# A change to a kernel

A Trainium2 kernel in Tile. Each change is traced through the code before it is run; then its result is given, and at the end why.

## The inputs

From the reference program:

~~~python
D_MODEL = 1024
BATCH = 1
SEQ = 512
DEPTH = 2
GRID_W = 64
CTX_LEN = 256
N_MIXERS = 3
HEAD_DIM = 64
ROPE_BASE = 10000.0
ROPE_PAIRS_PER_AXIS = HEAD_DIM // 4
Q_BLOCK = 128
NORM_EPS = 1e-6
NEG_INF = -1e30
DIFF_HEADS = D_MODEL // (2 * HEAD_DIM)
NA_HEADS = D_MODEL // HEAD_DIM
NA_KH_MAX = 8
NA_KW = 16
SWA_HEADS = D_MODEL // HEAD_DIM
SWA_KV_HEADS = SWA_HEADS // 4
SWA_WINDOW = 128
D_FF = 2816
CONV_W = 3
N_LAYERS_A = (DEPTH + N_MIXERS - 1) // N_MIXERS
N_LAYERS_B = (DEPTH + N_MIXERS - 2) // N_MIXERS
N_LAYERS_C = (DEPTH + N_MIXERS - 3) // N_MIXERS
DEPTH_2 = 1
CHUNK = 64
F_TINY = 1e-30
DN_HEADS = 4
DN_DK = 128
DN_DV = 128
DN_QK = DN_HEADS * DN_DK
DN_V = DN_HEADS * DN_DV
CONV_K = 3
HG_HEADS = 4
HG_DK = 128
HG_DV = 128
HG_K = HG_HEADS * HG_DK
HG_V = HG_HEADS * HG_DV
N_GROUPS = 4
EXPERTS_PER_GROUP = 8
N_EXPERTS = N_GROUPS * EXPERTS_PER_GROUP
TOP_K_IN_GROUP = 2
D_EXPERT = D_MODEL // 2
MOE_BLOCK = 128
N_IN = sum(IN_SIZES)
F32 = jnp.float32
def setup_inputs(seed=0):
    out = dict(first_inputs(seed))
    for name, value in second_inputs(seed + 1).items():
        if name != "x":
            out[name + "_2"] = value
    return out
def setup_inputs(seed=0):
    import zlib
    import numpy as np
    out = dict(_drawn_inputs(seed))
    spreads = {}
    factors = {'ffn_conv_b': 2.927,
     'ctx_2': 6.583,
     'c_ctx_2': 8.0,
     'b_ada_2': 2.958,
     'g_mix_2': 7.435,
     'g_ffn_2': 4.584,
     'g_final_2': 7.38,
     'dn_norm_g_2': 8.0,
     'hg_norm_g_2': 8.0,
     'b_router_grp_2': 37.717,
     'b_router_exp_2': 43.872}
    for name, (base, spread) in spreads.items():
        noise = np.random.default_rng([zlib.crc32(name.encode()), seed]).standard_normal(out[name].shape)
        drawn = base * np.exp(spread * noise) if base else spread * noise
        out[name] = jnp.asarray(drawn.astype(out[name].dtype))
    for name, factor in factors.items():
        out[name] = (out[name] * factor).astype(out[name].dtype)
    return out
~~~

## The kernel

This version passes the check below. Parts that the changes do not touch are left out, as marked.

~~~python
import math
from contextlib import ExitStack
import numpy as np
import concourse.bass as bass
import concourse.tile as tile
from concourse import mybir
F32 = mybir.dt.float32
FR = mybir.dt.float32r
I32 = mybir.dt.int32
OP = mybir.AluOpType
AF = mybir.ActivationFunctionType
AX = mybir.AxisListType
PSUM = bass.MemoryType.PSUM
P = 128
D = 1024
S = 512
C = 256
T = S + C
KD = D // P
DFF = 2816
NPAIR = DFF // P
EPS = 1e-6
LAM_INIT = 0.8 - 0.6 * math.exp(0.0)
class Pack:
    def __init__(self):
        self.off, self.parts, self.n = {}, [], 0
    def add(self, name, a):
        a = np.asarray(a)
        assert a.shape[0] == P and a.ndim == 2, (name, a.shape)
        self.off[name] = (self.n, a.shape[1])
        self.parts.append(a)
        self.n += a.shape[1]
def cols(v):
    v = np.asarray(v).reshape(-1)
    return v.reshape(-1, P).T
def kchunks(w, groups):
    k = w.shape[0] // P
    out = []
    for g in groups:
        sub = w[:, g] if not isinstance(g, slice) else w[:, g]
        out.append(sub.reshape(k, P, -1).transpose(1, 0, 2).reshape(P, -1))
    return np.stack(out)
def vchunks(w, c0):
    out = [rchunks(w[:, c0 + p * 256:c0 + (p + 1) * 256], 4, 256) for p in range(4)]
    return np.concatenate(out)
def rchunks(w, rows, ncol):
    k, n = w.shape[0] // P, w.shape[1]
    out = []
    for r in range(0, k, rows):
        for c in range(0, n, ncol):
            sub = w[r * P:(r + rows) * P, c:c + ncol]
            out.append(sub.reshape(rows, P, ncol).transpose(1, 0, 2).reshape(P, -1))
    return np.stack(out)
def rope_const():
    t = np.arange(S)
    row = (t // 64).astype(np.float32)
    col = (t % 64).astype(np.float32)
    inv = (np.float32(10000.0) ** (-np.arange(16, dtype=np.float32) / np.float32(16))).astype(np.float32)
    cs = np.zeros((P, 2, S), np.float32)
    for p in range(P):
        d = p % 64
        ang = (row if d < 32 else col) * inv[d % 16]
        cs[p, 0] = np.cos(ang)
        cs[p, 1] = np.sin(ang) * (-1.0 if d % 32 < 16 else 1.0)
    return cs.reshape(P, 2 * S)
# ... lines 66 to 72 left out
        st = np.clip(c - 8, 0, 48)
# ... lines 74 to 78 left out
    return np.concatenate(out, axis=2)
# ... lines 80 to 132 left out
NHD = 4
W_QKV, W_BA, W_HQ, W_HF, W_HI, W_Z, W_HZ, W_G = 0, 12, 13, 17, 25, 29, 33, 37
def win_chunks(w):
    sl = lambda c: w[:, c:c + P]
    g = [sl(j * 512 + h * P) for h in range(4) for j in range(3)]
    ba = np.zeros((w.shape[0], P), w.dtype)
    ba[:, :16] = w[:, 2048:2064]
    g.append(ba)
    for base, n in ((2064, 4), (2576, 8), (3600, 4), (1536, 4), (4112, 4), (4624, 16)):
        g += [sl(base + j * P) for j in range(n)]
    return np.concatenate([kchunks(x, [slice(0, P)]) for x in g])
def rows(v):
    return np.repeat(np.asarray(v).reshape(1, -1), P, axis=0)
# ... lines 146 to 169 left out
        lo = (r[:, None] // (2 * s) == r[None, :] // (2 * s)) & (r[:, None] // s > r[None, :] // s)
# ... lines 171 to 181 left out
NE = 32
BIG = 1 << 20
# ... lines 184 to 198 left out
PW = 0.8
def run(g):
    for _ in g:
        pass
# ... lines 203 to 229 left out
def fin(g):
    while True:
        try:
            next(g)
        except StopIteration as e:
            return e.value
def chain(*gs):
    for g in gs:
        yield from g
class Kern:
    def __init__(self, ctx, tc, I, off):
        self.ctx, self.tc, self.nc, self.I, self.off = ctx, tc, tc.nc, I, off
# ... lines 242 to 244 left out
        self.const = ctx.enter_context(tc.tile_pool(name="const", bufs=1))
        self.sm = ctx.enter_context(tc.tile_pool(name="sm", bufs=4))
        self.dram = ctx.enter_context(tc.tile_pool(name="dram", bufs=1, space=bass.MemoryType.DRAM))
# ... lines 248 to 254 left out
        self.ident = self.tl(self.const, [P, P], F32, "ident")
# ... lines 256 to 260 left out
    def tl(self, pool, shape, dt, tag, bufs=None):
        self.uid += 1
        return pool.tile(shape, dt, name=f"{tag}_{self.uid}", tag=tag, bufs=bufs)
    SETS = {AF.Exp: "natural_log_exp_and_others", AF.Ln: "natural_log_exp_and_others",
            AF.Silu: "silu_and_others", AF.Sigmoid: "sigmoid_and_others"}
    def act(self, out, in_, func, **kw):
        nc = self.nc
        want = self.SETS.get(func)
        if want is not None and want != self.cur_set:
            pre = nc.scalar.preload_act_table_set(want).ins
            for n in self.set_users:
                self.nosync(pre, n)
            self.cur_set, self.set_ins, self.set_users = want, pre.name, []
        r = nc.scalar.activation(out, in_, func, **kw)
        if want is not None:
            self.nosync(r.ins, self.set_ins)
            self.set_users.append(r.ins.name)
        return r
    def nosync(self, ins, name):
        self.tc.add_manual_dep(ins, name, mybir.DependencyInfo(
            mybir.DependencyClass.NoSync, mybir.DependencyReason.DATA), reason="order")
    def psum(self, nmm):
        self.pst.close()
        self.nmm = nmm
        self.ps = self.pools(self.pst, f"ps{nmm}", space=PSUM)
    def mm(self):
        return self.tl(self.ps, [P, 512], F32, "mm", self.nmm)
    def big(self):
        return self.tl(self.ps, [P, 1024], F32, "big", 2)
    def v(self, name, j=0, n=None):
        o, w = self.off[name]
        return self.vecs[:, o + j:o + j + (w - j if n is None else n)]
    def pools(self, stack, name, **kw):
        return stack.enter_context(self.tc.tile_pool(name=name, bufs=1, reuse_waits="tile", **kw))
    def load_raw(self, src):
        raw = self.tl(self.wp, [P, 1024], F32, "wraw", 2)[:, :src.shape[-1]]
        self.nc.sync.dma_start(out=raw, in_=src)
        return raw
    def load_w(self, src):
        raw = self.load_raw(src)
        n = src.shape[-1]
        hi = self.tl(self.wp, [P, 1024], FR, "whi", 3)[:, :n]
        lo = self.tl(self.wp, [P, 1024], FR, "wlo", 3)[:, :n]
        self.nc.scalar.activation(hi, raw, AF.Copy)
        self.nc.gpsimd.tensor_tensor(lo, raw, hi.bitcast(F32), op=OP.subtract)
        return hi, lo
    def mm3(self, w, kc, outs, first=True, last=True):
        for _ in self.g_mm3(w, kc, outs, first, last):
            pass
    def g_mm3(self, w, kc, outs, first=True, last=True):
        nc = self.nc
        whi, wlo = w
        nk = len(outs[0][1])
        for k in range(nk):
            sl = kc(k)
            for ps, xs in outs:
                nc.tensor.matmul(ps, whi[:, sl], xs[k][0], start=(first and k == 0), stop=False)
                nc.tensor.matmul(ps, whi[:, sl], xs[k][1], start=False, stop=False)
            for ps, xs in outs:
                nc.tensor.matmul(ps, wlo[:, sl], xs[k][0], start=False, stop=(last and k == nk - 1))
            yield sum(3 * ps.shape[-1] for ps, xs in outs)
    def ada_cond(self, names):
        cc = self.tl(self.const, [P, KD, 32], F32, f"cc{names[0]}")
        self.nc.vector.memset(cc, 0.0)
        for j, n in enumerate(names):
            self.act(cc[:, :, j], self.v(n), AF.Silu)
        return cc
    def ada_begin(self, cc, l, base):
        mod = self.tl(self.const, [P, 48, 2], F32, f"mod{l}")
        return dict(cc=cc, mod=mod, bias=f"ada_b{l}", base=base)
# ... lines 331 to 347 left out
        nc.vector.tensor_tensor(A["mod"][:, 4 * c:4 * c + 4, :],
                                pt[:, :P].rearrange("p (j r) -> p j r", j=4)[:, :, 0:2],
                                b.unsqueeze(2).to_broadcast([P, 4, 2]), op=OP.add)
    def norm_scale(self, mod, sc_idx, gain, which, tag):
        t = self.tl(self.const, [P, KD], F32, tag)
        self.nc.vector.scalar_tensor_tensor(t, mod[:, sc_idx * 8:sc_idx * 8 + 8, which], 1.0, gain,
                                            op0=OP.add, op1=OP.mult)
        return t
    def rstd_of(self, pool, ps, n, inv, tag="rstd"):
        nc = self.nc
        r = self.tl(pool, [P, n if tag == "orstd" else 512], F32, tag, 2)
        self.act(r[:, :n], ps[:, :n], AF.Ln, bias=self.epsb, scale=inv)
        self.act(r[:, :n], r[:, :n], AF.Exp, scale=-0.5)
        return r[:, :n]
    def sumsq(self, pool, src, n):
# ... lines 363 to 377 left out
        return self.rstd_of(pool, ps, n, 1.0 / D)
    def norm_T(self, pool, src, n, scale, shift, hhi, hlo, cm=False):
        nc = self.nc
        r = self.sumsq(pool, src, n)
        for k in range(KD):
# ... lines 383 to 391 left out
            nc.vector.tensor_tensor(hlo[:, k, :n], u, hhi[:, k, :n].bitcast(F32), op=OP.subtract)
    def split(self, hi, lo, src, eng=None):
        nc = self.nc
        nc.scalar.activation(hi, src, AF.Copy)
        (eng or nc.vector).tensor_tensor(lo, src, hi.bitcast(F32), op=OP.subtract)
    def diff_attn(self, hx, hc, xload, mod, extra):
        nc, I = self.nc, self.I
        st = ExitStack()
# ... lines 400 to 418 left out
        V = {}
# ... lines 420 to 517 left out
        QK = {}
        def proj(h):
            yield from proj_qk(h)
            if h % 2 == 0:
                yield from proj_v(h // 2)
# ... lines 523 to 551 left out
    def win_attn(self, hx, hc, xT, mod, filler=None):
        nc, I = self.nc, self.I
        st = ExitStack()
# ... lines 555 to 557 left out
        V, QK, AT = {}, {}, {}
# ... lines 559 to 643 left out
        def proj(t):
            yield from proj_qk(t)
            if t % 2 == 0:
                yield from proj_v(t // 2)
        def attn(t):
            for half in range(2):
                for j in range(2):
                    yield from soft(t, half, j)
                yield from av(t, half)
# ... lines 653 to 667 left out
    def ffn(self, l, hx, hc, xT, cT, mod, extra):
        nc, I = self.nc, self.I
        st = ExitStack()
        fp = self.pools(st, f"ffn{l}")
        streams = [(hx, S, 0)] + ([(hc, C, S)] if hc is not None else [])
        TT = sum(x[1] for x in streams)
        hk = [[(h[0][:, k, :], h[1][:, k, :]) for k in range(KD)] for h, n, o in streams]
        G = 4
# ... lines 676 to 716 left out
        for c0 in range(0, NPAIR, G):
            F = []
# ... lines 719 to 722 left out
        st.close()
    def norm_block(self, l, xT, cT, mod, gain, sci, shi, ctx=True, cm=False):
        st = ExitStack()
        np_ = self.pools(st, f"norm{l}_{sci}")
# ... lines 727 to 738 left out
    def load_xc(self, pool, cpool):
        xT = self.tl(pool, [P, KD, S], F32, "xT", 1)
        cT = self.tl(cpool, [P, KD, C], F32, "cT", 1)
        for g in range(4):
            self.nc.sync.dma_start(out=xT[:, 2 * g:2 * g + 2], in_=self.I["xT"][:, 2 * g:2 * g + 2])
        for g in range(2):
            self.nc.sync.dma_start(out=cT[:, 4 * g:4 * g + 4], in_=self.I["cT"][:, 4 * g:4 * g + 4])
        return xT, cT
    def wtile(self, idx, hk, n):
        w = self.load_w(self.I["w_in"][idx])
        ps = self.mm()
        yield from self.g_mm3(w, lambda k: slice(k * P, (k + 1) * P), [(ps[:, :n], hk)])
        return ps
# ... lines 752 to 775 left out
    def hg_consts(self, pool):
        self.mres = self.tl(pool, [P, 4, P], F32, "mres", 1)
        self.nc.vector.memset(self.mres, 1.0)
        self.nc.vector.memset(self.mres[:, :, 0:1], 0.0)
# ... lines 780 to 782 left out
        def pv(ps):
            return ps[:, :n].rearrange("p (r c) -> p c r", c=64) if x else ps[:, :n]
        def ov(t):
            return t.rearrange("p (c r) -> p c r", r=8) if x else t
# ... lines 787 to 801 left out
        tp = self.mm()
# ... lines 803 to 807 left out
    def hg_main(self, ap, R, S, o_hg=None):
# ... lines 809 to 813 left out
        K, lf = [], []
# ... lines 815 to 860 left out
        if x:
# ... lines 862 to 873 left out
            for i, s in enumerate((64, 32, 16, 8, 4, 2, 1)):
                nb = n // (2 * s)
                D = self.tl(ap, [P, 4, n // 2], F32, "hD", 1)
# ... lines 877 to 889 left out
                E = self.tl(ap, [P, 4, n // 2], F32, "hE", 2)
# ... lines 891 to 920 left out
        st = [S[0], S[1]]
# ... lines 922 to 958 left out
    def dn_proj(self, ap, h, hk, n, x, R):
        nc = self.nc
        for j, nm in enumerate("qkv"):
            if nm == "q" and not x:
                continue
            ps = yield from self.wtile(W_QKV + h * 3 + j, hk, n)
            c = self.tl(ap, [P, n], F32, "d" + nm, self.dn_bufs)
            tap = [self.v(f"dc{t}{nm}", h, 1) for t in range(3)]
            nc.scalar.activation(c, ps[:, :n], AF.Copy, scale=tap[1])
            nc.vector.scalar_tensor_tensor(c[:, 1:], ps[:, :n - 1], tap[0], c[:, 1:], op0=OP.mult, op1=OP.add)
            nc.vector.scalar_tensor_tensor(c[:, :n - 1], ps[:, 1:n], tap[2], c[:, :n - 1], op0=OP.mult, op1=OP.add)
            R[nm, h] = c
    def dn_ba(self, ap, hk, n, G):
# ... lines 972 to 976 left out
        tp = self.mm()
# ... lines 978 to 981 left out
        TG = self.tl(ap, [P, nt, 16], F32, "dTG", 1)
# ... lines 983 to 989 left out
        self.act(e, e, AF.Exp, scale=-1.0)
# ... lines 991 to 1012 left out
        tp = self.mm()
# ... lines 1014 to 1019 left out
    def row(self, ps, gT, r):
        g = slice(r % 4 * 32, r % 4 * 32 + 32)
        self.nc.tensor.matmul(ps, self.sel[g, r // 4], gT[g], start=True, stop=True)
    def dn_pre(self, ap, hs, n, x, R, G, B):
# ... lines 1024 to 1026 left out
        M = nh * 2 * nt
# ... lines 1028 to 1059 left out
        AT = self.tl(ap, [P, M, P], F32, "dAT", 1)
        for hi, h in enumerate(hs):
# ... lines 1062 to 1097 left out
        T = self.tl(ap, [P, M, P], F32, "dT", 1)
        TT = self.tl(ap, [P, M, P], F32, "dTT", 1)
        L = T[:, :half]
        nc.vector.transpose(L.rearrange("p m c -> p (m c)"), AT[:, :half].rearrange("p m c -> p (m c)"))
        NP = 4 * M
# ... lines 1103 to 1135 left out
        bc = lambda m: m.unsqueeze(1).to_broadcast([P, nt, P])
        grp = [(hi, h, d, slice(d * half + hi * nt, d * half + (hi + 1) * nt)) for hi, h in enumerate(hs)
               for d in range(2)]
        def mm4(lhs, rhs):
            ps = self.mm()
            for t in range(nt):
                nc.tensor.matmul(ps[:, t * P:(t + 1) * P], lhs[:, t], rhs[:, t], start=True, stop=True)
            return c3(ps[:, :n])
        for hi, h, d, m in grp:
# ... lines 1145 to 1153 left out
        for hi, h, d, m in grp:
# ... lines 1155 to 1173 left out
    def dn_scan(self, ap, hs, n, x, G, B, S, o_dn=None):
        nc = self.nc
        nt = n // P
        st = {(h, d): (S[h, d] if x else None) for h in hs for d in range(2)}
# ... lines 1178 to 1228 left out
    def ctx_states(self, mod, SD, SH):
        nc, I = self.nc, self.I
        st = ExitStack()
# ... lines 1232 to 1245 left out
        R, G, B = {}, {}, {}
# ... lines 1247 to 1249 left out
        def hg(h):
            Q = {}
            yield from self.hg_proj(ap, h, hk, C, False, Q)
            yield from self.hg_main(ap, Q, [None, None, SH[h, 0], SH[h, 1]])
        def dn():
            yield from self.dn_pre(ap, list(range(4)), C, False, R, G, B)
            yield from self.dn_scan(ap, list(range(4)), C, False, G, B, SD)
# ... lines 1257 to 1260 left out
        st = ExitStack()
# ... lines 1262 to 1278 left out
    def mixer(self, hx, SD, SH, mpool):
        nc, I = self.nc, self.I
        hk = [(hx[0][:, k, :], hx[1][:, k, :]) for k in range(KD)]
        st = ExitStack()
# ... lines 1283 to 1285 left out
        G = {}
        run(self.dn_ba(op, hk, S, G))
        s1 = ExitStack()
# ... lines 1289 to 1292 left out
        Q = [dict() for _ in range(4)]
# ... lines 1294 to 1297 left out
        s1.close()
        s1 = ExitStack()
        ap = self.pools(s1, "dnx")
        self.dn_bufs, self.dn_tb, self.dn_t = 2, 4, 6
        R, B = {}, {}
        def zt(base, o, pool):
            for h in range(4):
                ps = yield from self.wtile(base + h, hk, S)
                s = self.tl(pool, [P, S], F32, "dt", self.dn_t)
                self.act(s, ps, AF.Sigmoid)
                nc.vector.tensor_tensor(s, ps, s, op=OP.mult)
                nc.gpsimd.tensor_tensor(o[:, h], o[:, h], s, op=OP.mult)
# ... lines 1310 to 1313 left out
            def dn():
                yield from self.dn_pre(ap, hs, S, True, R, G, B)
                yield from self.dn_scan(ap, hs, S, True, G, B, SD, o_dn)
            merge(dn(), zt(W_HZ, o_hg, ap) if p == 0 else None, 1.0)
        run(zt(W_Z, o_dn, ap))
        s1.close()
        ap = self.pools(st, "mrg")
        ys = []
        for o, nm in ((o_dn, "yd"), (o_hg, "yh")):
            hi, lo = (self.tl(ap, [P, 4, S], FR, f"{nm}{j}", 1) for j in range(2))
            for h in range(4):
                self.split(hi[:, h], lo[:, h], o[:, h])
            ys.append([(hi[:, k], lo[:, k]) for k in range(4)])
        mp = mpool()
        m = [self.tl(mp, [P, KD, S], FR, f"m{j}", 1) for j in range(2)]
        for d in range(KD):
            acc = None
            for j, nm in enumerate(("dn", "hg")):
                pg = fin(self.wtile(W_G + j * 8 + d, hk, S))
                sg = self.tl(ap, [P, S], F32, f"sg{j}", 2 - j)
                self.act(sg, pg, AF.Sigmoid)
                wb = self.load_w(I["w_" + nm][d])
                pb = self.mm()
                self.mm3(wb, lambda k: slice(k * P, (k + 1) * P), [(pb, ys[j])])
                nc.vector.tensor_tensor(sg, sg, pb, op=OP.mult)
                if j == 0:
                    acc = sg
            nc.gpsimd.tensor_tensor(acc, acc, sg, op=OP.add)
            self.split(m[0][:, d], m[1][:, d], acc)
        st.close()
        return m
    def row_bcast(self, pool, tag, col):
        nc = self.nc
        o = self.tl(pool, [P, D], F32, tag, 1)
        for hf in range(2):
            dg = self.tl(pool, [P, 4, P], F32, "diag", 2)
            for j in range(4):
                nc.gpsimd.tensor_scalar(dg[:, j], self.ident, col(4 * hf + j), 0.0, op0=OP.mult, op1=OP.add)
            ps = self.mm()
            nc.tensor.matmul(ps, self.ones, dg.rearrange("p a b -> p (a b)"), start=True, stop=True)
            nc.scalar.activation(o[:, hf * 512:(hf + 1) * 512], ps, AF.Copy)
        return o
    def moe_begin(self, ctx, mod):
        nc, I = self.nc, self.I
        cp = self.mc = self.pools(ctx, "moec", side="right")
        gs = self.norm_scale(mod, 4, self.v("g_ffn_2"), 0, "gs2")
        mcol = lambda i: (lambda k: mod[:, i * 8 + k, 0:1])
        self.bc = {"g1": self.row_bcast(cp, "bg1", mcol(2)), "gs": self.row_bcast(cp, "bgs", lambda k: gs[:, k:k + 1]),
                   "sh": self.row_bcast(cp, "bsh", mcol(3)), "g2": self.row_bcast(cp, "bg2", mcol(5)),
                   "gf": self.row_bcast(cp, "bgf", lambda k: self.v("g_final_2", k, 1))}
        self.wrt = self.tl(cp, [P, KD, P], F32, "wrt", 1)
        nc.sync.dma_start(out=self.wrt, in_=I["w_rt"].rearrange("p (k n) -> p k n", k=KD))
        self.brt = self.tl(cp, [P, 40], F32, "brt", 1)
        nc.sync.dma_start(out=self.brt, in_=I["b_rt"])
        io = self.tl(cp, [P, 32], I32, "io32i", 1)
        nc.gpsimd.iota(io, [[1, 32]], base=0, channel_multiplier=0)
        self.io32 = self.tl(cp, [P, 32], F32, "io32", 1)
        nc.vector.tensor_copy(self.io32, io)
        self.ust = self.tl(cp, [P, P], F32, "ust", 1)
        nc.vector.tensor_tensor(self.ust, self.cst[:, 2], self.ident, op=OP.subtract)
        self.rec = self.tl(cp, [P, 4, 2, 4], I32, "rec", 1)
        nc.gpsimd.iota(self.rec[:, :, :, 0], [[P, 4], [0, 2]], base=0, channel_multiplier=1)
        nc.gpsimd.iota(self.rec[:, :, :, 1], [[2 * P, 4], [1, 2]], base=0, channel_multiplier=2)
        nc.gpsimd.iota(self.rec[:, :, :, 3], [[0, 4], [0, 2]], base=0, channel_multiplier=0)
        self.tab = self.tl(self.dram, [P * NE, 4], I32, "tab", 1)
        ini = self.tl(cp, [P, NE, 4], I32, "tabi", 1)
        nc.gpsimd.iota(ini, [[4, NE], [1, 4]], base=BIG, channel_multiplier=4 * NE)
        nc.sync.dma_start(out=self.tab.rearrange("(r e) w -> r e w", e=NE), in_=ini)
        self.tabi = ini
        self.hrow = self.tl(self.dram, [S, D], F32, "hrow", 1)
        self.yrow = self.tl(self.dram, [2 * S, D], F32, "yrow", 1)
        self.OH = self.tl(cp, [P, 4, 2, NE], F32, "OH", 1)
        self.RK = self.tl(cp, [P, 4, 2], F32, "RK", 1)
    def out_and_route(self, xp, ap, m, fbt):
        nc, I = self.nc, self.I
        W = []
        for k in range(KD):
            raw = self.tl(ap, [P, D], F32, "woraw", 2)
            nc.sync.dma_start(out=raw, in_=I["w_out"][k])
            hi = self.tl(ap, [P, D], FR, "wohi", KD)
            lo = self.tl(ap, [P, D], FR, "wolo", KD)
            nc.scalar.activation(hi, raw, AF.Copy)
            (nc.vector if k % 2 else nc.gpsimd).tensor_tensor(lo, raw, hi.bitcast(F32), op=OP.subtract)
            W.append((hi, lo))
        self.xt = self.tl(xp, [P, 4, D], F32, "xt", 1)
        cum = None
        for t in range(4):
# ... lines 1401 to 1404 left out
            ssq = self.tl(ap, [P, 2], F32, "ssq", 2)
            for hf in range(2):
                n = slice(hf * 512, (hf + 1) * 512)
                ps = self.mm()
                for k in range(KD):
# ... lines 1410 to 1412 left out
                nc.vector.tensor_tensor(x[:, n], ps, self.bc["g1"][:, n], op=OP.mult)
# ... lines 1414 to 1424 left out
                nc.vector.scalar_tensor_tensor(h[:, n], x[:, n], r, self.bc["gs"][:, n], op0=OP.mult, op1=OP.mult)
                nc.vector.tensor_tensor(h[:, n], h[:, n], self.bc["sh"][:, n], op=OP.add)
# ... lines 1427 to 1461 left out
            nc.vector.tensor_tensor(gs, tp2[:, 0:1], tp2[:, 1:2], op=OP.add)
            nc.vector.reciprocal(gs, gs)
            nc.vector.tensor_scalar(tp2, tp2, den[:, 0:1], gs, op0=OP.mult, op1=OP.mult)
            nc.vector.tensor_copy(self.rec[:, t, :, 2].bitcast(F32), tp2)
            oh = self.OH[:, t]
            for j in range(2):
                nc.vector.tensor_scalar(oh[:, j], self.io32, ef[:, j:j + 1], None, op0=OP.is_equal)
            both = sm("both", 32)
            nc.vector.tensor_tensor(both, oh[:, 0], oh[:, 1], op=OP.add)
# ... lines 1471 to 1482 left out
            for j in range(2):
                nc.vector.tensor_tensor(mx, oh[:, j], pr[:, :32], op=OP.mult)
                nc.vector.tensor_reduce(rk[:, j:j + 1], mx, axis=AX.X, op=OP.add)
            sf, si = sm("sf", 2), self.tl(ap, [P, 2], I32, "si", 4)
            nc.vector.scalar_tensor_tensor(sf, rk, 32.0, ef, op0=OP.mult, op1=OP.add)
            nc.vector.tensor_copy(si, sf)
            for j in range(2):
                nc.gpsimd.indirect_dma_start(
                    out=self.tab, out_offset=bass.IndirectOffsetOnAxis(ap=si[:, j:j + 1], axis=0),
                    in_=self.rec[:, t, j], in_offset=None, bounds_check=P * NE - 1, oob_is_err=False)
        pc = self.mm()
        nc.tensor.matmul(pc[:, :32], self.ones, cum, start=True, stop=True)
# ... lines 1495 to 1497 left out
        nc.vector.tensor_scalar(ov[:, :32], self.cnt, -128.0, 0.0, op0=OP.add, op1=OP.max)
        nc.vector.tensor_reduce(ov[:, 32:], ov[:, :32], axis=AX.X, op=OP.add)
        self.ovi = self.tl(self.mc, [P, 1], I32, "ovi", 1)
        nc.vector.tensor_copy(self.ovi, ov[:, 32:])
    def split_w(self, pool, raw, i):
        nc = self.nc
        r = raw[:, i * 1024:(i + 1) * 1024]
        hi = self.tl(pool, [P, 1024], FR, "ehi", self.ehi_bufs)
        lo = self.tl(pool, [P, 1024], FR, "elo", self.ehi_bufs)
        nc.scalar.activation(hi, r, AF.Copy)
        self.nsp += 1
        if self.nsp % 3:
            nc.vector.tensor_tensor(lo, r, hi.bitcast(F32), op=OP.subtract)
        else:
            nc.gpsimd.tensor_tensor(lo, r, hi.bitcast(F32), op=OP.subtract)
        return hi, lo
    def gather(self, pool, xg, tb):
        self.nc.gpsimd.indirect_dma_start(
            out=xg, out_offset=None, in_=self.hrow, in_offset=bass.IndirectOffsetOnAxis(ap=tb[:, 0:1], axis=0),
            bounds_check=S - 1, oob_is_err=False)
    def block(self, pool, xg, tb, load):
        nc = self.nc
        xhi = self.tl(pool, [P, KD, P], FR, "xhi", 2)
        xlo = self.tl(pool, [P, KD, P], FR, "xlo", 2)
        for hf in range(2):
            tp = self.mm()
            for k in range(4):
                nc.tensor.transpose(tp[:, k * P:(k + 1) * P], xg[:, (4 * hf + k) * P:(4 * hf + k + 1) * P], self.ident)
            self.split(xhi[:, 4 * hf:4 * hf + 4], xlo[:, 4 * hf:4 * hf + 4], tp.rearrange("p (k q) -> p k q", k=4))
        pg, pu = self.mm(), self.mm()
        for k in range(KD):
            if k % 2 == 0:
                raw = load(k // 2)
            hi, lo = self.split_w(pool, raw, k % 2)
            st, sp = k == 0, k == KD - 1
            for a, w, s0, s1 in ((xhi, hi, st, False), (xhi, lo, False, False), (xlo, hi, False, sp)):
                nc.tensor.matmul(pg, a[:, k], w[:, :512], start=s0, stop=s1)
                nc.tensor.matmul(pu, a[:, k], w[:, 512:], start=s0, stop=s1)
        f = self.tl(pool, [P, 512], F32, "ef", 2)
        self.act(f, pg, AF.Silu)
        nc.vector.tensor_tensor(f, f, pu, op=OP.mult)
        tp = self.mm()
        for k in range(4):
            nc.tensor.transpose(tp[:, k * P:(k + 1) * P], f[:, k * P:(k + 1) * P], self.ident)
        fhi = self.tl(pool, [P, 4, P], FR, "fhi", 2)
        flo = self.tl(pool, [P, 4, P], FR, "flo", 2)
        self.split(fhi, flo, tp.rearrange("p (k q) -> p k q", k=4))
        py = [self.mm(), self.mm()]
        for k in range(4):
            if k % 2 == 0:
                raw = load(4 + k // 2)
            hi, lo = self.split_w(pool, raw, k % 2)
            st, sp = k == 0, k == 3
            for a, w, s0, s1 in ((fhi, hi, st, False), (fhi, lo, False, False), (flo, hi, False, sp)):
                for n in range(2):
                    nc.tensor.matmul(py[n], a[:, k], w[:, n * 512:(n + 1) * 512], start=s0, stop=s1)
        y = self.tl(pool, [P, D], F32, "ey", 2)
        gate = tb[:, 2:3].bitcast(F32)
        nc.scalar.activation(y[:, :512], py[0], AF.Copy, scale=gate)
        nc.vector.tensor_scalar(y[:, 512:], py[1], gate, None, op0=OP.mult)
        nc.gpsimd.indirect_dma_start(
            out=self.yrow, out_offset=bass.IndirectOffsetOnAxis(ap=tb[:, 1:2], axis=0), in_=y, in_offset=None,
            bounds_check=2 * S - 1, oob_is_err=False)
    def moe(self, ctx, out):
        nc, I = self.nc, self.I
        st = ExitStack()
        ep = self.pools(st, "moe")
        self.ehi_bufs, self.eraw_bufs, self.nsp = 3, 8, 0
        xgs = [self.tl(ep, [P, D], F32, f"xg{i}", 1) for i in range(3)]
        for x in xgs:
            nc.gpsimd.memset(x, 0.0)
        tb = self.tl(ep, [P, NE, 4], I32, "tb", 1)
        nc.sync.dma_start(out=tb, in_=self.tab.rearrange("(r e) w -> r e w", e=NE))
        ix = self.tl(ep, [P, NE, 4], I32, "ix", 1)
        nc.vector.tensor_copy(ix, tb)
        def load(e, c):
            raw = self.tl(ep, [P, 2048], F32, "eraw", self.eraw_bufs)
            nc.sync.dma_start(out=raw, in_=I["w_exp"][e, c])
            return raw
        self.gather(ep, xgs[0], ix[:, 0])
        for e in range(NE):
            if e + 1 < NE:
                self.gather(ep, xgs[(e + 1) % 3], ix[:, e + 1])
            self.block(ep, xgs[e % 3], ix[:, e], lambda c: load(e, c))
        n = nc.values_load(self.ovi[0:1, 0:1], min_val=0, max_val=2 * S)
        self.cur_set, self.set_users = None, []
        with self.tc.If(n > 0):
            self.overflow(ep, xgs)
        self.cur_set, self.set_users = None, []
        for t in range(4):
            yy = self.tl(ep, [P, 2, D], F32, "eraw", self.eraw_bufs)
            nc.sync.dma_start(out=yy, in_=self.yrow[t * 256:(t + 1) * 256].rearrange("(p j) d -> p j d", j=2))
            x = self.xt[:, t]
            y0 = yy[:, 0]
            nc.vector.tensor_tensor(y0, y0, yy[:, 1], op=OP.add)
            nc.gpsimd.tensor_tensor(y0, y0, self.bc["g2"], op=OP.mult)
            nc.vector.tensor_tensor(x, x, y0, op=OP.add)
            ss = self.tl(ep, [P, 1], F32, "fss", 2)
            nc.scalar.activation(y0, x, AF.Square, accum_out=ss)
            self.act(ss, ss, AF.Ln, bias=self.epsb, scale=1.0 / D)
            self.act(ss, ss, AF.Exp, scale=-0.5)
            nc.vector.scalar_tensor_tensor(y0, x, ss, self.bc["gf"], op0=OP.mult, op1=OP.mult)
            nc.sync.dma_start(out=out[t * P:(t + 1) * P], in_=y0)
        st.close()
    def overflow(self, ep, xgs):
        nc, I = self.nc, self.I
        NX = 8
        sm = lambda tag, w, dt=F32: self.tl(ep, [P, w], dt, tag, 1)
        def above(dst, tmp, src):
            nc.vector.tensor_scalar(dst, src, 128.0, None, op0=OP.is_ge)
            for v in (256.0, 384.0):
                nc.vector.tensor_scalar(tmp, src, v, None, op0=OP.is_ge)
                nc.vector.tensor_tensor(dst, dst, tmp, op=OP.add)
        ex, end, start, tmp, cm = sm("vex", 32), sm("vend", 32), sm("vst", 32), sm("vtm", 32), sm("vcm", 32)
        nc.vector.tensor_scalar(cm, self.cnt, -1.0, None, op0=OP.add)
        above(ex, tmp, cm)
        one = sm("vone", 32)
        nc.vector.memset(one, 1.0)
        nc.vector.tensor_tensor_scan(end, one, ex, 0.0, op0=OP.mult, op1=OP.add)
        nc.vector.tensor_tensor(start, end, ex, op=OP.subtract)
        xe = sm("vxe", NX)
        for x in range(NX):
            nc.vector.tensor_scalar(tmp, end, float(x), None, op0=OP.is_le)
            nc.vector.tensor_reduce(xe[:, x:x + 1], tmp, axis=AX.X, op=OP.add)
        pi = sm("vpi", 6, I32)
        nc.gpsimd.iota(pi, [[P, 6]], base=0, channel_multiplier=1)
        pf = sm("vpf", 6)
        nc.vector.tensor_copy(pf, pi)
        wf = self.tl(ep, [P, NX, 6], F32, "vwf", 1)
        wi = self.tl(ep, [P, NX, 6], I32, "vwi", 1)
        nc.vector.scalar_tensor_tensor(wf, xe.unsqueeze(2).to_broadcast([P, NX, 6]), 6.0 * P,
                                       pf.unsqueeze(1).to_broadcast([P, NX, 6]), op0=OP.mult, op1=OP.add)
        nc.vector.tensor_copy(wi, wf)
        xtab = self.tl(self.dram, [P * NX, 4], I32, "xtab", 1)
        nc.sync.dma_start(out=xtab.rearrange("(r e) w -> r e w", e=NX), in_=self.tabi[:, :NX])
        q, r, s, si = sm("vq", 2), sm("vr", 2), sm("vs", 2), sm("vsi", 2, I32)
        t2 = sm("vt2", 2)
        for t in range(4):
            rk = self.RK[:, t]
            above(q, t2, rk)
            for j in range(2):
                nc.vector.tensor_tensor(tmp, self.OH[:, t, j], start, op=OP.mult)
                nc.vector.tensor_reduce(s[:, j:j + 1], tmp, axis=AX.X, op=OP.add)
            nc.vector.scalar_tensor_tensor(r, q, -128.0, rk, op0=OP.mult, op1=OP.add)
            nc.vector.scalar_tensor_tensor(s, r, float(NX), s, op0=OP.mult, op1=OP.add)
            nc.vector.tensor_tensor(s, s, q, op=OP.add)
            nc.vector.tensor_scalar(q, q, 0.0, float(BIG), op0=OP.is_equal, op1=OP.mult)
            nc.vector.scalar_tensor_tensor(s, s, -1.0, q, op0=OP.add, op1=OP.add)
            nc.vector.tensor_copy(si, s)
            for j in range(2):
                nc.gpsimd.indirect_dma_start(
                    out=xtab, out_offset=bass.IndirectOffsetOnAxis(ap=si[:, j:j + 1], axis=0),
                    in_=self.rec[:, t, j], in_offset=None, bounds_check=P * NX - 1, oob_is_err=False)
        tb = self.tl(ep, [P, NX, 4], I32, "vtb", 1)
        nc.sync.dma_start(out=tb, in_=xtab.rearrange("(r e) w -> r e w", e=NX))
        wrows = I["w_exp"].rearrange("e c p n -> (e c p) n")
        for x in range(NX - 1):
            def load(c):
                raw = self.tl(ep, [P, 2048], F32, "eraw", self.eraw_bufs)
                nc.vector.memset(raw, 0.0)
                nc.gpsimd.indirect_dma_start(
                    out=raw, out_offset=None, in_=wrows,
                    in_offset=bass.IndirectOffsetOnAxis(ap=wi[:, x, c:c + 1], axis=0),
                    bounds_check=NE * 6 * P - 1, oob_is_err=False)
                return raw
            self.gather(ep, xgs[x % 3], tb[:, x])
            self.block(ep, xgs[x % 3], tb[:, x], load)
def build(tc, I, off, out):
    with ExitStack() as ctx:
        K = Kern(ctx, tc, I, off)
        nc = tc.nc
        c1, c2 = K.ada_cond(("c0", "c1")), K.ada_cond(("c2", "cc2"))
        A = [K.ada_begin(c1, 0, 0), K.ada_begin(c1, 1, 48), K.ada_begin(c2, 2, 96)]
        mod = [a["mod"] for a in A]
        st = ExitStack()
        xp0 = K.pools(st, "x0")
        xT, cT = K.load_xc(xp0, xp0)
        for c in range(4):
            K.ada_chunk(A[0], c)
        hx, hc = K.norm_block(0, xT, cT, mod[0], "norm_mix0", 1, 0)
        st.close()
        cst, xst = ExitStack(), ExitStack()
        def xload():
            xp = K.pools(xst, "xp", side="right")
            return K.load_xc(xp, K.pools(cst, "cp", side="right"))
        xT, cT = K.diff_attn(hx, hc, xload, mod[0], lambda h: K.ada_chunk(A[0], h + 4))
        hx, hc = K.norm_block(0, xT, cT, mod[0], "norm_ffn0", 4, 3)
        K.ffn(0, hx, hc, xT, cT, mod[0], lambda j: K.ada_chunk(A[1], j // 2) if j % 2 == 0 and j < 22 else None)
        K.ada_chunk(A[1], 11)
        hx, hc = K.norm_block(1, xT, cT, mod[1], "norm_mix1", 1, 0, cm=True)
        cst.close()
        K.win_attn(hx, hc, xT, mod[1])
        hx, _ = K.norm_block(1, xT, cT, mod[1], "norm_ffn1", 4, 3, ctx=False)
        K.ffn(1, hx, None, xT, None, mod[1], lambda j: K.ada_chunk(A[2], j // 2) if j % 2 == 0 and j < 22 else None)
        K.ada_chunk(A[2], 11)
        K.hst.close()
        K.psum(8)
        b2st = ExitStack()
        b2p = K.pools(b2st, "b2c")
        SD = {(h, d): K.tl(b2p, [P, P], F32, f"SD{h}{d}") for h in range(4) for d in range(2)}
        K.b2_consts(b2p)
        SH = {(h, d): K.tl(b2p, [P, P], F32, f"SH{h}{d}") for h in range(4) for d in range(2)}
        K.ctx_states(mod[2], SD, SH)
        hxst = ExitStack()
        hp = K.pools(hxst, "hx2")
        hx = [K.tl(hp, [P, KD, S], FR, f"hx2{j}", 1) for j in range(2)]
        fbt = K.close_first(xT, hx, mod[2])
        xst.close()
        mst = ExitStack()
        def mpool():
            K.moe_begin(ctx, mod[2])
            return K.pools(mst, "m", side="right")
        m = K.mixer(hx, SD, SH, mpool)
        hxst.close()
        b2st.close()
        K.wst.close()
        xp = K.pools(ctx, "xt")
        s2 = ExitStack()
        K.out_and_route(xp, K.pools(s2, "wo"), m, fbt)
        s2.close()
        mst.close()
        K.moe(ctx, out)
def kernel(**inputs):
    import concourse.bacc as bacc
# ... lines 1722 to 1725 left out
    for n, v in a.items():
        v = np.ascontiguousarray(v)
        arrays[f"in_{n}_dram"] = v
        I[n] = nc.dram_tensor(f"in_{n}_dram", v.shape, mybir.dt.from_np(v.dtype), kind="ExternalInput").ap()
    out = nc.dram_tensor("out_0_dram", (1, S, D), F32, kind="ExternalOutput").ap()
# ... lines 1731 to 1735 left out
~~~

## The check

Each version is built for the chip and then run in the instruction-level simulator with its race detector on. The run must end, and the outputs must be finite and agree with the reference within bounds. A version can fail by a data race, a semaphore race, a deadlock, NaN or inf, wrong values, a read of memory that it has not written, or a refusal by the build. The simulator fills memory that was never written with NaN and refuses most reads of bytes that still belong to an earlier tile. Tile gives a tile its slot at its first write; tiles of one tag take their slots in the order in which the code first writes them, while other ready work may be reordered; a deadlock over slots is found when the kernel is built.

## Change 1, to the kernel above

~~~diff
--- before.py
+++ after.py
@@ -1342,26 +1342,28 @@
             self.split(m[0][:, d], m[1][:, d], acc)
         st.close()
         return m
-    def row_bcast(self, pool, tag, col):
+    def row_bcast(self, pool, tmp, tag, col):
         nc = self.nc
         o = self.tl(pool, [P, D], F32, tag, 1)
         for hf in range(2):
-            dg = self.tl(pool, [P, 4, P], F32, "diag", 2)
+            dg = self.tl(tmp, [P, 4, P], F32, "diag", 2)
             for j in range(4):
                 nc.gpsimd.tensor_scalar(dg[:, j], self.ident, col(4 * hf + j), 0.0, op0=OP.mult, op1=OP.add)
             ps = self.mm()
             nc.tensor.matmul(ps, self.ones, dg.rearrange("p a b -> p (a b)"), start=True, stop=True)
             nc.scalar.activation(o[:, hf * 512:(hf + 1) * 512], ps, AF.Copy)
         return o
-    def moe_begin(self, ctx, mod):
+    def moe_begin(self, ctx, tctx, mod):
         nc, I = self.nc, self.I
         cp = self.mc = self.pools(ctx, "moec", side="right")
+        tp = self.pools(tctx, "moet", side="right")
         gs = self.norm_scale(mod, 4, self.v("g_ffn_2"), 0, "gs2")
         mcol = lambda i: (lambda k: mod[:, i * 8 + k, 0:1])
-        self.bc = {"g1": self.row_bcast(cp, "bg1", mcol(2)), "gs": self.row_bcast(cp, "bgs", lambda k: gs[:, k:k + 1]),
-                   "sh": self.row_bcast(cp, "bsh", mcol(3)), "g2": self.row_bcast(cp, "bg2", mcol(5)),
-                   "gf": self.row_bcast(cp, "bgf", lambda k: self.v("g_final_2", k, 1))}
-        self.wrt = self.tl(cp, [P, KD, P], F32, "wrt", 1)
+        bc = lambda pool, tag, col: self.row_bcast(pool, tp, tag, col)
+        self.bc = {"g1": bc(tp, "bg1", mcol(2)), "gs": bc(tp, "bgs", lambda k: gs[:, k:k + 1]),
+                   "sh": bc(tp, "bsh", mcol(3)), "g2": bc(cp, "bg2", mcol(5)),
+                   "gf": bc(cp, "bgf", lambda k: self.v("g_final_2", k, 1))}
+        self.wrt = self.tl(tp, [P, KD, P], F32, "wrt", 1)
         nc.sync.dma_start(out=self.wrt, in_=I["w_rt"].rearrange("p (k n) -> p k n", k=KD))
         self.brt = self.tl(cp, [P, 40], F32, "brt", 1)
         nc.sync.dma_start(out=self.brt, in_=I["b_rt"])
@@ -1506,79 +1508,126 @@
         lo = self.tl(pool, [P, 1024], FR, "elo", self.ehi_bufs)
         nc.scalar.activation(hi, r, AF.Copy)
         self.nsp += 1
-        if self.nsp % 3:
-            nc.vector.tensor_tensor(lo, r, hi.bitcast(F32), op=OP.subtract)
-        else:
-            nc.gpsimd.tensor_tensor(lo, r, hi.bitcast(F32), op=OP.subtract)
+        e = nc.vector if self.nsp % 3 else nc.gpsimd
+        e.tensor_tensor(lo, r, hi.bitcast(F32), op=OP.subtract)
         return hi, lo
-    def gather(self, pool, xg, tb):
+    def gather(self, xg, tb):
         self.nc.gpsimd.indirect_dma_start(
             out=xg, out_offset=None, in_=self.hrow, in_offset=bass.IndirectOffsetOnAxis(ap=tb[:, 0:1], axis=0),
             bounds_check=S - 1, oob_is_err=False)
-    def block(self, pool, xg, tb, load):
-        nc = self.nc
-        xhi = self.tl(pool, [P, KD, P], FR, "xhi", 2)
-        xlo = self.tl(pool, [P, KD, P], FR, "xlo", 2)
-        for hf in range(2):
+    def blocks(self, ep, xgs, tbs, load):
+        nc = self.nc
+        nb = len(tbs)
+        seq = []
+        for b in range(nb + 1):
+            if b < nb:
+                seq += [(b, k) for k in range(KD)]
+            if b:
+                seq += [(b - 1, KD + k) for k in range(4)]
+        conv, raws, state = [], {}, {}
+        X, F, GU, Y = {}, {}, {}, {}
+        def convert(upto):
+            while len(conv) < min(upto, len(seq)):
+                b, k = seq[len(conv)]
+                if k % 2 == 0:
+                    raws[0] = load(b, k // 2)
+                conv.append(self.split_w(ep, raws[0], k % 2))
+        def x_in(b):
+            xhi = self.tl(ep, [P, KD, P], FR, "xhi", 2)
+            xlo = self.tl(ep, [P, KD, P], FR, "xlo", 2)
+            xg = xgs[b % len(xgs)]
+            for hf in range(2):
+                tp = self.mm()
+                for k in range(4):
+                    nc.tensor.transpose(tp[:, k * P:(k + 1) * P], xg[:, (4 * hf + k) * P:(4 * hf + k + 1) * P], self.ident)
+                self.split(xhi[:, 4 * hf:4 * hf + 4], xlo[:, 4 * hf:4 * hf + 4], tp.rearrange("p (k q) -> p k q", k=4))
+            X[b] = xhi, xlo
+        def gate(b):
+            pg, pu = GU.pop(b)
+            f = self.tl(ep, [P, 512], F32, "ef", 2)
+            self.act(f, pg, AF.Silu)
+            nc.vector.tensor_tensor(f, f, pu, op=OP.mult)
+            F[b] = f
+        def f_in(b):
+            f = F[b]
             tp = self.mm()
             for k in range(4):
-                nc.tensor.transpose(tp[:, k * P:(k + 1) * P], xg[:, (4 * hf + k) * P:(4 * hf + k + 1) * P], self.ident)
-            self.split(xhi[:, 4 * hf:4 * hf + 4], xlo[:, 4 * hf:4 * hf + 4], tp.rearrange("p (k q) -> p k q", k=4))
-        pg, pu = self.mm(), self.mm()
-        for k in range(KD):
-            if k % 2 == 0:
-                raw = load(k // 2)
-            hi, lo = self.split_w(pool, raw, k % 2)
-            st, sp = k == 0, k == KD - 1
-            for a, w, s0, s1 in ((xhi, hi, st, False), (xhi, lo, False, False), (xlo, hi, False, sp)):
-                nc.tensor.matmul(pg, a[:, k], w[:, :512], start=s0, stop=s1)
-                nc.tensor.matmul(pu, a[:, k], w[:, 512:], start=s0, stop=s1)
-        f = self.tl(pool, [P, 512], F32, "ef", 2)
-        self.act(f, pg, AF.Silu)
-        nc.vector.tensor_tensor(f, f, pu, op=OP.mult)
-        tp = self.mm()
-        for k in range(4):
-            nc.tensor.transpose(tp[:, k * P:(k + 1) * P], f[:, k * P:(k + 1) * P], self.ident)
-        fhi = self.tl(pool, [P, 4, P], FR, "fhi", 2)
-        flo = self.tl(pool, [P, 4, P], FR, "flo", 2)
-        self.split(fhi, flo, tp.rearrange("p (k q) -> p k q", k=4))
-        py = [self.mm(), self.mm()]
-        for k in range(4):
-            if k % 2 == 0:
-                raw = load(4 + k // 2)
-            hi, lo = self.split_w(pool, raw, k % 2)
-            st, sp = k == 0, k == 3
-            for a, w, s0, s1 in ((fhi, hi, st, False), (fhi, lo, False, False), (flo, hi, False, sp)):
-                for n in range(2):
-                    nc.tensor.matmul(py[n], a[:, k], w[:, n * 512:(n + 1) * 512], start=s0, stop=s1)
-        y = self.tl(pool, [P, D], F32, "ey", 2)
-        gate = tb[:, 2:3].bitcast(F32)
-        nc.scalar.activation(y[:, :512], py[0], AF.Copy, scale=gate)
-        nc.vector.tensor_scalar(y[:, 512:], py[1], gate, None, op0=OP.mult)
-        nc.gpsimd.indirect_dma_start(
-            out=self.yrow, out_offset=bass.IndirectOffsetOnAxis(ap=tb[:, 1:2], axis=0), in_=y, in_offset=None,
-            bounds_check=2 * S - 1, oob_is_err=False)
+                nc.tensor.transpose(tp[:, k * P:(k + 1) * P], f[:, k * P:(k + 1) * P], self.ident)
+            fhi = self.tl(ep, [P, 4, P], FR, "fhi", 2)
+            flo = self.tl(ep, [P, 4, P], FR, "flo", 2)
+            self.split(fhi, flo, tp.rearrange("p (k q) -> p k q", k=4))
+            F[b] = fhi, flo
+        def y_out(b):
+            py = Y.pop(b)
+            y = self.tl(ep, [P, D], F32, "ey", 2)
+            g = tbs[b][:, 2:3].bitcast(F32)
+            nc.scalar.activation(y[:, :512], py[0], AF.Copy, scale=g)
+            nc.vector.tensor_scalar(y[:, 512:], py[1], g, None, op0=OP.mult)
+            return y
+        def scatter(b, y):
+            nc.gpsimd.indirect_dma_start(
+                out=self.yrow, out_offset=bass.IndirectOffsetOnAxis(ap=tbs[b][:, 1:2], axis=0), in_=y, in_offset=None,
+                bounds_check=2 * S - 1, oob_is_err=False)
+        def ahead(b):
+            if b < nb:
+                self.gather(xgs[b % len(xgs)], tbs[b])
+        ahead(0)
+        ahead(1)
+        convert(self.ehi_bufs - 1)
+        x_in(0)
+        y = None
+        for i, (b, k) in enumerate(seq):
+            hi, lo = conv[i]
+            convert(i + self.ehi_bufs)
+            if k < KD:
+                if k == 0:
+                    GU[b] = self.mm(), self.mm()
+                xhi, xlo = X[b]
+                st, sp = k == 0, k == KD - 1
+                for a, w, s0, s1 in ((xhi, hi, st, False), (xhi, lo, False, False), (xlo, hi, False, sp)):
+                    for n in range(2):
+                        nc.tensor.matmul(GU[b][n], a[:, k], w[:, n * 512:(n + 1) * 512], start=s0, stop=s1)
+                if k == 2 and y is not None:
+                    scatter(b - 2, y)
+                    y = None
+                if k == KD - 1:
+                    gate(b)
+                    ahead(b + 2)
+                    if b + 1 < nb:
+                        x_in(b + 1)
+                    if b == 0:
+                        f_in(0)
+            else:
+                k -= KD
+                if k == 0:
+                    if y is not None:
+                        scatter(b - 1, y)
+                    Y[b] = self.mm(), self.mm()
+                fhi, flo = F[b]
+                st, sp = k == 0, k == 3
+                for a, w, s0, s1 in ((fhi, hi, st, False), (fhi, lo, False, False), (flo, hi, False, sp)):
+                    for n in range(2):
+                        nc.tensor.matmul(Y[b][n], a[:, k], w[:, n * 512:(n + 1) * 512], start=s0, stop=s1)
+                if k == 3:
+                    y = y_out(b)
+                    if b + 1 < nb:
+                        f_in(b + 1)
+        scatter(nb - 1, y)
     def moe(self, ctx, out):
         nc, I = self.nc, self.I
         st = ExitStack()
         ep = self.pools(st, "moe")
-        self.ehi_bufs, self.eraw_bufs, self.nsp = 3, 8, 0
+        self.ehi_bufs, self.eraw_bufs, self.nsp = 5, 7, 0
         xgs = [self.tl(ep, [P, D], F32, f"xg{i}", 1) for i in range(3)]
         for x in xgs:
             nc.gpsimd.memset(x, 0.0)
         tb = self.tl(ep, [P, NE, 4], I32, "tb", 1)
         nc.sync.dma_start(out=tb, in_=self.tab.rearrange("(r e) w -> r e w", e=NE))
-        ix = self.tl(ep, [P, NE, 4], I32, "ix", 1)
-        nc.vector.tensor_copy(ix, tb)
         def load(e, c):
             raw = self.tl(ep, [P, 2048], F32, "eraw", self.eraw_bufs)
             nc.sync.dma_start(out=raw, in_=I["w_exp"][e, c])
             return raw
-        self.gather(ep, xgs[0], ix[:, 0])
-        for e in range(NE):
-            if e + 1 < NE:
-                self.gather(ep, xgs[(e + 1) % 3], ix[:, e + 1])
-            self.block(ep, xgs[e % 3], ix[:, e], lambda c: load(e, c))
+        self.blocks(ep, xgs, [tb[:, e] for e in range(NE)], load)
         n = nc.values_load(self.ovi[0:1, 0:1], min_val=0, max_val=2 * S)
         self.cur_set, self.set_users = None, []
         with self.tc.If(n > 0):
@@ -1651,17 +1700,14 @@
         tb = self.tl(ep, [P, NX, 4], I32, "vtb", 1)
         nc.sync.dma_start(out=tb, in_=xtab.rearrange("(r e) w -> r e w", e=NX))
         wrows = I["w_exp"].rearrange("e c p n -> (e c p) n")
-        for x in range(NX - 1):
-            def load(c):
-                raw = self.tl(ep, [P, 2048], F32, "eraw", self.eraw_bufs)
-                nc.vector.memset(raw, 0.0)
-                nc.gpsimd.indirect_dma_start(
-                    out=raw, out_offset=None, in_=wrows,
-                    in_offset=bass.IndirectOffsetOnAxis(ap=wi[:, x, c:c + 1], axis=0),
-                    bounds_check=NE * 6 * P - 1, oob_is_err=False)
-                return raw
-            self.gather(ep, xgs[x % 3], tb[:, x])
-            self.block(ep, xgs[x % 3], tb[:, x], load)
+        def load(x, c):
+            raw = self.tl(ep, [P, 2048], F32, "eraw", self.eraw_bufs)
+            nc.vector.memset(raw, 0.0)
+            nc.gpsimd.indirect_dma_start(
+                out=raw, out_offset=None, in_=wrows, in_offset=bass.IndirectOffsetOnAxis(ap=wi[:, x, c:c + 1], axis=0),
+                bounds_check=NE * 6 * P - 1, oob_is_err=False)
+            return raw
+        self.blocks(ep, xgs, [tb[:, x] for x in range(NX - 1)], load)
 def build(tc, I, off, out):
     with ExitStack() as ctx:
         K = Kern(ctx, tc, I, off)
@@ -1705,7 +1751,7 @@
         xst.close()
         mst = ExitStack()
         def mpool():
-            K.moe_begin(ctx, mod[2])
+            K.moe_begin(ctx, mst, mod[2])
             return K.pools(mst, "m", side="right")
         m = K.mixer(hx, SD, SH, mpool)
         hxst.close()
~~~

### Trace

1. The diff, in order.
 - `row_bcast` takes a pool `tmp` for "diag" (2 slots of 2 KiB).
 - `moe_begin` takes `tctx` and opens a right-side pool "moet". "bg1", "bgs", "bsh", "diag" and "wrt" move there from "moec".
 - `split_w` picks its engine through `e`. `gather` loses its `pool` argument.
 - `block` becomes `blocks`, a pipeline over `seq`. It uses tags ehi, elo, eraw, xhi, xlo, ef, fhi, flo, ey and PSUM tag "mm".
 - `moe`: `ehi_bufs` 3→5, `eraw_bufs` 8→7, `ix` removed, `tb` read directly.
 - `overflow`: `load(x, c)` and one `blocks` call over NX-1 = 7 blocks. `build` passes `mst`.

2. Pool nesting. On the right side "moec" opens in `ctx`, then "moet" in `mst`, then "m" in `mst`. `mst.close()` unwinds "m" and then "moet", leaving "moec" below, so the stack order holds. "moec" receives tiles after "moet" opens (`brt`, `OH`). The base version already did this kind of thing: `self.ovi = self.tl(self.mc, ...)` comes after "m" was opened on the same side. So a pool is not frozen when the next one opens.

3. Do readers of the moved tiles outlive `mst.close()`? `bc["g1"]`, `bc["gs"]` and `bc["sh"]` are read in `out_and_route`, which precedes `mst.close()`. The reader of `wrt` is not printed. Part of `out_and_route` is left out, but the only calls after the close are in `K.moe(ctx, out)`. There `moe` and its helpers, all printed, read `bc["g2"]`, `bc["gf"]`, `cnt`, `OH`, `RK`, `rec`, `tabi` and `ovi`. Of these, the ones created in printed lines still come from `cp` or `self.mc`. `cnt` is created in a left-out line that the diff does not alter. No late reader appears.

4. Space. During the mixer and `out_and_route`, "moec" plus "moet" hold the same tiles as before, so the sum is unchanged. In `moe`, ehi and elo go from 3·8 to 5·8 KiB (+16), eraw from 64 to 56 (−8), and `ix` frees 512 bytes: +7.5 KiB. The right side loses bg1, bgs and bsh (12 KiB), wrt (4 KiB) and diag (4 KiB): −20 KiB. The net is 12.5 KiB less than the fitting version.

5. `seq` by hand. Trip b=0 adds (0,0..7). b=1 adds (1,0..7) and (0,8..11). b=2 adds (2,0..7) and (1,8..11). b=31 adds (31,0..7) and (30,8..11). b=32 adds only (31,8..11). Every run starts at an even k and has even length, so the pair sharing `raws[0]` is never split. `load(b, k // 2)` gives c=0..3 for the first part and 4, 5 for k=8..11, as the old `load(4 + k // 2)` did.

6. Converted weights. `convert(4)` makes items 0..3. At i=0 `convert(5)` writes item 4, so five are live in five slots. At i=1 item 5 needs the slot of item 0, whose matmuls were traced on trip 0. In general item i+4 replaces item i−1, never item i. At the end `min(upto, len(seq))` stops at 384 = 32·12, and `conv[383]` exists. Could item 5 wait on something that itself waits on item 5? Its predecessor's readers need only earlier items, so there is no cycle. Each raw is read by two conversions before the next load is traced, so seven slots suffice.

7. PSUM, eight "mm" banks. `x_in(0)` uses two in turn. `GU[0]` takes two. At k=7 `gate(0)` reads both, `x_in(1)` uses two and `f_in(0)` one. Then come `GU[1]`, `gate(1)`, `x_in(2)`, `Y[0]`, `y_out(0)` and `f_in(1)`. `GU[b+1]` is popped by `gate` before `Y[b]` is first written, so no more than two accumulators are open at once. Is an accumulation group broken by interleaving? The Trainium skill's page on PSUM says a first matmul clears the bits of its whole bank on the quadrants written. Each group has its own bank, and only (b, k=0) with `s0=True` clears it. Item order inside a group stays k=0..7, or 0..3 for Y.

8. Is `F[b]` ever the wrong kind? `F[0]` is f after `gate(0)` and becomes (fhi, flo) by `f_in(0)` in the same trip. `F[1]` is f after `gate(1)`, while (0,8..11) reads `F[0]`. `f_in(1)` follows `y_out(0)`, before (1,8). For b=31, `gate(31)` comes, then `f_in(31)` at (30,11) because 31 < 32, then (31,8). Tag "ef" never holds more than one unread tile, and fhi is rewritten only after its predecessor's matmuls are traced.

9. Scatter indices. `y_out(0)` happens at (0,11). At (2,2) `scatter(b - 2, y)` is block 0, and y becomes None. `y_out(1)` at (1,11) is scattered at (3,2). At the end `y_out(30)` is pending when (31,8) runs `scatter(b - 1, y)` = 30. Then `y_out(31)` is sent by `scatter(nb - 1, y)`. Each block is scattered once, under its own table column, before `values_load`. With nb=7 the tail has the same form: 5 at (6,8), then 6. "ey" has two slots and at most one waits.

10. Gather buffers. `ahead(0)` and `ahead(1)` fill xg0 and xg1. At (0,7) `ahead(2)` fills xg2 and `x_in(1)` reads xg1. At (1,7) `ahead(3)` overwrites xg0, read earlier by `x_in(0)`, and `x_in(2)` reads xg2. At (30,7) `ahead(32)` does nothing, and `x_in(31)` reads xg1, filled by `ahead(31)` at (29,7). Rows skipped by the bounds check hold the memset zeros or older finite rows, so no NaN enters. xhi of b+1 coexists only with xhi of b: two slots.

11. `tb` without `ix`. `tb` is an int32 tile written whole by one DMA. Its readers are the indirect DMAs (columns 0 and 1), ScalarE `scale=g` and VectorE's pointer scalar. The skill's page on VectorE allows a `[P,1]` operand at its own dtype, and `bitcast(F32)` restores the gate bits. Removing the copy leaves the gate no less accurate. The waits that went with `ix` become waits on the DMA writing `tb`, which the tile dependency supplies. Empty entries are at least 2^20: out of bounds for both 511 and 1023, with a tiny finite gate.

12. `overflow` load: `wi[:, x, c:c + 1]` has x up to 6 and c up to 5, inside [P, 8, 6]. The memset precedes each weight gather into the same raw. `wi` and `tb` are written before the call. `xgs` keep finite contents from the main phase.

13. Table sets. The only table-set call inside `blocks` is Silu. In the branch `cur_set` is reset beforehand, so a preload precedes it, and Copy conversions request no set. Preloading waits only on earlier traced users, giving no backward edge. `split_w` targets VectorE or GpSimd with SBUF operands only, so GpSimd never meets PSUM.

14. Weighing. No fault survived. The riskiest new access is the five-deep conversion ahead of the matmuls. It is closed by `convert(i + self.ehi_bufs)`, which reaches only item i+4 and reuses item i−1. The second risk, the early release of "moet", closes because `mst.close()` follows `out_and_route` and `moe` reads only g2 and gf. The unseen lines of `out_and_route` leave a small remainder. The forecast is a pass.

Verdict before the run: it passes the check (chance of passing: 90 in 100).

### Result

The version passed the check.

## Why change 1 passed

A near version produced NaN or inf:

~~~text
NonfiniteError: yrow_4762_24502 has 3072 nan elements, 1.171875%
~~~

From that version to this one:

~~~diff
--- before.py
+++ after.py
@@ -1601,4 +1601,6 @@
                 k -= KD
                 if k == 0:
+                    if y is not None:
+                        scatter(b - 1, y)
                     Y[b] = self.mm(), self.mm()
                 fhi, flo = F[b]
~~~

The easiest place to break is the tail of the delayed scatter. `y_out(b)` leaves a result pending in the single name `y`, and `if k == 2 and y is not None` normally sends it two blocks later. `seq` ends with (30,8..11) and then (31,8..11). No block 32 supplies a k == 2 trip after `y_out(30)`. Only `scatter(b - 1, y)` at (31,8) sends block 30 before `y = y_out(b)` rebinds the name; `scatter(nb - 1, y)` sends only block 31.

The near version differs by exactly those two lines. Its block 30 is computed and never stored. The message reports 3072 nan elements in `yrow`. That is three rows of 1024, and 1.171875% makes the tested read 262144 elements, the 256 rows of one `self.yrow[t * 256:(t + 1) * 256]` load. The three rows are likely block 30's entries in that slice. The message names neither block nor slice.

The rule is from the code and the checker: every computed block must be stored once, and unwritten float DRAM reads as NaN in the simulator. The same guard sends block 5 when `overflow` passes seven blocks. Whether that branch was taken is not shown by the run. On a chip the near version would read leftover DRAM bytes (not run).

The trace in hindsight. Step 9 decided it. It found that `y_out(30)` is still pending when (31,8) runs `scatter(b - 1, y)`, and it repeated the tail for seven blocks. The near run confirms that this line is needed. Step 14 ranked the conversion depth and the release of "moet" above that tail, though the near run broke at the tail. Step 3 leaned on left-out lines of `out_and_route` and on the unseen creation of `cnt`. Step 2 leaned on builder behaviour inferred from the `ovi` tile. The pass settles in the simulator that these pools build and that no late read fails on the paths that the run took. It does not settle the chip.

To carry over. When a loop is software-pipelined so that a result is stored in a later block's trip, walk the last two blocks by hand and check that each pending result is sent before its name is rebound.
